# A change to a kernel

A Trainium2 kernel in raw Bass. Each change is traced through the code before it is run; then its result is given, and at the end why.

## The inputs

From the reference program:

~~~python
D_MODEL = 1024
BATCH = 1
SEQ = 2048
DEPTH = 1
DEC_BATCH = 8
DEC_SEQ = 16
PAST_LEN = 512
CHUNK = 64
D_MIX = 2 * D_MODEL
D_SSM = D_MIX // 2
SSD_HEAD_DIM = 64
N_SSD_HEADS = D_SSM // SSD_HEAD_DIM
N_SSD_GROUPS = 2
D_STATE = 128
CONV_W = 4
CONV_DIM = D_SSM + 2 * N_SSD_GROUPS * D_STATE
D_ATT = D_MIX - D_SSM
ATT_HEAD_DIM = 128
N_ATT_HEADS = D_ATT // ATT_HEAD_DIM
N_KV_HEADS = 2
IDX_HEADS = 8
IDX_DIM = 64
TOPK_MAX = 256
Q_BLOCK = 128
ALPHA = (2.0 * DEPTH) ** 0.25
BETA = (8.0 * DEPTH) ** -0.25
LN_EPS = 1e-5
RMS_EPS = 1e-5
SPLITS = (D_SSM,
          CONV_DIM,
          N_SSD_HEADS,
          N_ATT_HEADS * ATT_HEAD_DIM,
          N_KV_HEADS * ATT_HEAD_DIM,
          N_KV_HEADS * ATT_HEAD_DIM,
          D_ATT,
          IDX_HEADS * IDX_DIM,
          IDX_DIM,
          IDX_HEADS)
D_IN = sum(SPLITS)
kernel_name = 'hybrid_ssd_dsa_streaming_step'
F32 = jnp.float32
_drawn_inputs = setup_inputs
def setup_inputs(seed: int = 0) -> dict:
    key = jax.random.key(seed)
    ks = jax.random.split(key, 18)
    nrm = jax.random.normal
    dt0 = jnp.exp(jax.random.uniform(ks[9], (N_SSD_HEADS,), minval=math.log(1e-3), maxval=math.log(1e-1)))
    return {
        'x_prompt': nrm(ks[0], (BATCH, SEQ, D_MODEL), F32),
        'x_sample': nrm(ks[1], (DEC_BATCH, DEC_SEQ, D_MODEL), F32),
        'cache_k': nrm(ks[2], (DEC_BATCH, PAST_LEN, N_KV_HEADS, ATT_HEAD_DIM), F32),
        'cache_v': nrm(ks[3], (DEC_BATCH, PAST_LEN, N_KV_HEADS, ATT_HEAD_DIM), F32),
        'cache_kidx': nrm(ks[4], (DEC_BATCH, PAST_LEN, IDX_DIM), F32),
        'state_ssm': 0.1 * nrm(ks[5], (DEC_BATCH, N_SSD_HEADS, SSD_HEAD_DIM, D_STATE), F32),
        'state_conv': nrm(ks[6], (DEC_BATCH, CONV_W - 1, CONV_DIM), F32),
        'w_in': nrm(ks[7], (D_MODEL, D_IN), F32) * D_MODEL ** -0.5,
        'conv_w': nrm(ks[8], (CONV_W, CONV_DIM), F32) * CONV_W ** -0.5,
        'conv_b': 0.01 * nrm(ks[10], (CONV_DIM,), F32),
        'dt_bias': dt0 + jnp.log(-jnp.expm1(-dt0)),
        'a_log': jnp.log(jax.random.uniform(ks[11], (N_SSD_HEADS,), minval=1.0, maxval=16.0)),
        'd_skip': 1.0 + 0.1 * nrm(ks[12], (N_SSD_HEADS,), F32),
        'ssd_norm_w': 1.0 + 0.1 * nrm(ks[13], (D_SSM,), F32),
        'w_out': nrm(ks[14], (D_MIX, D_MODEL), F32) * (D_MIX ** -0.5) * BETA,
        'ln_g': 1.0 + 0.1 * nrm(ks[15], (D_MODEL,), F32),
        'ln_b': 0.01 * nrm(ks[16], (D_MODEL,), F32),
    }
def setup_inputs(seed=0):
    import zlib
    import numpy as np
    out = dict(_drawn_inputs(seed))
    spreads = {}
    factors = {'conv_b': 3.419, 'd_skip': 2.823, 'ln_b': 5.74}
    for name, (base, spread) in spreads.items():
        noise = np.random.default_rng([zlib.crc32(name.encode()), seed]).standard_normal(out[name].shape)
        drawn = base * np.exp(spread * noise) if base else spread * noise
        out[name] = __import__('jax').numpy.asarray(drawn.astype(out[name].dtype))
    for name, factor in factors.items():
        out[name] = (out[name] * factor).astype(out[name].dtype)
    return out
~~~

## The kernel

This version passes the check below. Parts that the changes do not touch are left out, as marked.

~~~python
from contextlib import ExitStack
import numpy as np
import concourse.bass as bass
from concourse import mybir
from concourse.alu_op_type import AluOpType as ALU
F32 = mybir.dt.float32
BF16 = mybir.dt.bfloat16
I32 = mybir.dt.int32
F32R = mybir.dt.float32r
ACT = mybir.ActivationFunctionType
P = 128
D = 1024
SEQ = 2048
NB, NT = 8, 16
PAST = 512
CHUNK = 64
H, HP, NS = 16, 64, 128
DS = H * HP
CONVC = DS + 4 * NS
AH, HD, KVG = 8, 128, 2
IH, ID = 8, 64
TOPK = 256
TOPK_S = (PAST + NT) // 4
LS = PAST + NT
ALPHA = 2.0 ** 0.25
SLOPES = [2.0 ** (-8.0 * h / AH) for h in range(1, AH + 1)]
EPS = 1e-5
BIG = 1e30
FLOOR = -3e38
KT = D // P
TILES = SEQ // P
ST = TILES
TOK = SEQ + P
# ... lines 34 to 38 left out
SEL0 = TOPK // P
SEL = [ST] + list(range(SEL0, TILES))
def keys_of(t):
    return LS if t == ST else P * (t + 1)
SOFF = {}
# ... lines 44 to 58 left out
def conv_tile(dve, v, rp, rs, acc, par, last3, conv, n):
    wgt = [par[:, NB * 3 + j:NB * 3 + j + 1] for j in range(4)]
    bias = par[:, NB * 3 + 4:NB * 3 + 5]
# ... lines 62 to 74 left out
def wait(eng, sem, value):
    if value > 0:
        eng.wait_ge(sem, value)
SBUF_END = 229344
class Build:
    def __init__(self, nc, ins, outs):
        self.nc, self.ins = nc, ins
# ... lines 82 to 90 left out
        self.v_p, self.v_s = (a.rearrange("b s g d -> (b s) (g d)") for a in (self.v_p, self.v_s))
        self.ki_p, self.ki_s = self.ki_p.rearrange("b s d -> (b s) d"), self.ki_s.rearrange("b s d -> (b s) d")
        self.featT = nc.dram_tensor("featT", [22, P, TOK], F32).ap()
# ... lines 94 to 96 left out
        self.y_ssd = nc.dram_tensor("y_ssd", [TOK, DS], F32).ap()
# ... lines 98 to 100 left out
    def map(self, stage, offset):
        nc, at = self.nc, [offset]
        def place(name, shape, dt=F32):
            n = int(np.prod(shape[1:])) * (2 if dt in (BF16, mybir.dt.int16) else 4)
            t = nc.alloc_sbuf_tensor_at(f"{stage}_{name}", shape, dt, offset=self.base + at[0])
            at[0] += -(-n // 32) * 32
            assert self.base + at[0] <= SBUF_END, (stage, name, at[0])
            place.end = at[0]
            return t
        return place
# ... lines 111 to 115 left out
    def sem(name):
        s = ctx.enter_context(nc.semaphore(name))
        ctx.callback(nc.gpsimd.sem_clear, s)
        return s
    return sem
def stage_index(nc, b):
    with ExitStack() as ctx:
        sem = semaphores(nc, ctx)
        PS, S = b.PS, b.S
        NW = 4 * P + ID + H + IH
# ... lines 126 to 134 left out
        own = []
# ... lines 136 to 139 left out
        raw = S[:, 0:KT * NW].rearrange("p (k c) -> p k c", c=NW)
# ... lines 141 to 156 left out
        c_in, raw_in, w_hi, w_lo = sem("c_in"), [sem(f"raw_in{i}") for i in range(3)], sem("w_hi"), sem("w_lo")
# ... lines 158 to 165 left out
        proj, q_hi, q_lo = sem("proj"), sem("q_hi"), sem("q_lo")
        k_raw, k_hi, k_lo = sem("k_raw"), sem("k_hi"), sem("k_lo")
# ... lines 168 to 224 left out
        with nc.Block() as block:
# ... lines 226 to 289 left out
            def _(pe):
                mm = nc.tensor.matmul
# ... lines 292 to 374 left out
            def _(act):
                cp = nc.scalar.copy
# ... lines 377 to 426 left out
            def _(dve):
# ... lines 428 to 497 left out
                for t in range(SEL0, TILES):
                    end = SOFF[t] + keys_of(t)
                    v.memset(S[0:CHUNK, end - CHUNK:end], FLOOR)
def stage_project(nc, b):
    with ExitStack() as ctx:
        sem = semaphores(nc, ctx)
        PS, S = b.PS, b.S
        m = b.map("project", b.work)
        HALF = [(0, 9), (9, TILES + 1)]
        HW = 9 * P
        xp = [m("xh3", [P, KT, HW], F32R), m("xl3", [P, KT, HW], F32R)]
        raw = m("raw3", [P, 2, 4, 2 * P])
# ... lines 510 to 543 left out
        NF = len(fcols)
        cols = fcols + tcols
# ... lines 546 to 549 left out
        LATE = (len(cols) - NF) * (HALF[1][1] - HALF[1][0])
# ... lines 551 to 588 left out
        SUM = [SEL.index(t) for t in range(TILES - 1, 9, -1)]
# ... lines 590 to 592 left out
        PASSES, PASS_US = 33, 19.0
# ... lines 594 to 613 left out
        with nc.Block() as block:
# ... lines 615 to 673 left out
            def _(pe):
# ... lines 675 to 689 left out
                for blk in range(NBLK):
# ... lines 691 to 693 left out
                    while r < used[blk]:
                        _, n, kind, i, c0, w = outs[r]
                        own = hf * len(cols) + n
# ... lines 697 to 724 left out
            def _(act):
                def high(blk):
# ... lines 727 to 738 left out
                ac = nc.scalar.activation
# ... lines 740 to 749 left out
                for blk in range(NBLK):
                    while r < used[blk]:
# ... lines 752 to 754 left out
                        for q in range(q, q + sums_before[r]):
                            j, rows = SUM[q % len(SUM)], (junk, tie)[q % 2]
                            L, into = keys_of(SEL[j]), above if q // len(SUM) == PASSES - 1 else count
# ... lines 758 to 804 left out
            def _(dve):
# ... lines 806 to 809 left out
                def counts(n, against, op, into):
# ... lines 811 to 817 left out
                    def direct(i):
                        q, j = n * len(DIRECT) + i, DIRECT[i]
                        L = keys_of(SEL[j])
# ... lines 821 to 830 left out
                dt, NTL = b.dt, TILES + 1
# ... lines 832 to 883 left out
                for j in range(NSEL):
                    L = keys_of(SEL[j])
# ... lines 886 to 911 left out
def stage_ssd(nc, b):
    with ExitStack() as ctx:
        sem = semaphores(nc, ctx)
        sb = b.map("ssd", b.work)
        PS = b.PS
        NTL = TILES + 1
# ... lines 918 to 928 left out
        xw, xw_s, skip = sb("xw", [P, DS]), sb("xw_s", [P, DS]), sb("skip", [P, 2, DS])
        gz = sb("gate_and_g", [P, 4 * DS])
        zs = gz[:, 0:2 * DS].rearrange("p (s c) -> p s c", s=2)
        g = gz[:, 2 * DS:].rearrange("p (s c) -> p s c", s=2)
# ... lines 933 to 935 left out
        identb, laterb = sb("identb", [P, P], BF16), sb("laterb", [P, 2, P], BF16)
        sq = sb("sq", [P, DS // 2])
# ... lines 938 to 943 stand in the diff
        aexp = sb("aexp", [P, DS])
        btok_s = sb("btok_s", [P, 2, NS])
        ends = sb("ends", [27, 3, 512])
        sn = b.map("ssd_low", b.s_at)("sn", [P, 8, NB, NS])
        u_in, c_in, k_in = sem("u_in"), sem("c_in"), sem("k_in")
        x_in = [sem(f"x_in{i}") for i in range(3)]
        sn_in = [sem("sn_in0"), sem("sn_in1")]
        l_turned, l_out, l_st, bs_turned, bs_out = (sem("l_turned"), sem("l_out"), sem("l_st"), sem("bs_turned"),
# ... lines 952 to 957 left out
        yo_ready, yo_used, yd_ready, y_used = sem("yo_ready"), sem("yo_used"), sem("yd_ready"), sem("y_used")
        st_ready, s_new, s_scaled = sem("st_ready"), sem("s_new"), sem("s_scaled")
        ln_ready, xw_ready, sk_ready = sem("ln_ready"), sem("xw_ready"), sem("sk_ready")
        xws_ready = sem("xws_ready")
        y_skip, g_ready, norm = sem("y_skip"), sem("g_ready"), sem("norm")
        zs_in = [sem("zs_in0"), sem("zs_in1")]
        ys_st = [sem("ys_st0"), sem("ys_st1")]
        fin_turned, fin_out, out_st = sem("fin_turned"), sem("fin_out"), sem("out_st")
# ... lines 966 to 971 stand in the diff
            return slice(order[p] * P, (order[p] + 1) * P)
        def bc(ap, n):
            return ap.unsqueeze(2).to_broadcast([P, ap.shape[1], n])
        def heads(ap):
            return ap.rearrange("p (h c) -> p h c", c=HP)
        with nc.Block() as block:
            @block.sync
            def _(sp):
                sp.dma_start(upto[:], b.ins["c_upto"]).then_inc(u_in, 16)
                def load_x(p):
                    wait(sp, y_skip, p - 2)
                    sp.dma_start(x[:, p % 3, :], b.x_tok[own(p), :]).then_inc(x_in[p % 3], 16)
                def load_state(k):
                    sp.dma_start(sn[:, :, k, :], b.ins["state_ssm"].rearrange(
                        "b (q r) p n -> (r p) q b n", r=2)[:, :, k]).then_inc(sn_in[k % 2], 16)
# ... lines 987 to 992 stand in the diff
                load_state(1)
                load_x(0)
                sp.dma_start(dsk[:, :], b.ins["d_skip"].partition_broadcast(P)).then_inc(k_in, 16)
# ... lines 996 to 1000 left out
                for i in range(3):
                    sp.wait_ge(l_out, i + 1)
                    cols = slice(512 * i, 512 * (i + 1))
                    sp.dma_start(b.conv_p.rearrange("b j c -> (b j) c")[:, cols], ends[0:3, i, :]).then_inc(l_st, 16)
                    sp.dma_start(b.conv_s.rearrange("b j c -> (b j) c")[:, cols], ends[3:27, i, :]).then_inc(l_st, 16)
                sp.wait_ge(at_ready, 2)
                load_gate(0)
                for p in range(NTL):
# ... lines 1009 to 1015 stand in the diff
                        q = p - 2
# ... lines 1017 to 1028 stand in the diff
                mm = nc.tensor.matmul
                def head(p):
                    t, cols = order[p], own(p)
                    v = int(t == ST)
                    wait(pe, m_ready, 2 * p)
                    mm(PS[:, 6, 0:H], upto[:, v, :], a[:, t, :], start=True, stop=True)
# ... lines 1035 to 1159 left out
            def _(act):
                ac = nc.scalar.activation
                def factors(p):
# ... lines 1163 to 1169 left out
                    ac(ex[:, p % 3, :], e3[:, p % 3, :], ACT.Exp).then_inc(ex_ready, 1)
                    wait(act, st_ready, p - 2)
                    nc.scalar.copy(btok[:, p % 2], PS[:, 7, 0:2 * NS].rearrange("p (g n) -> p g n", g=2)
                                   ).then_inc(bt_out, 1)
                def decays(p):
                    for gr in range(2):
                        act.wait_ge(seg_done, 2 * p + gr + 1)
                        ac(seg[:, p % 2, gr], seg[:, p % 2, gr], ACT.Exp).then_inc(dec_ready, 1)
# ... lines 1178 to 1183 stand in the diff
                def skipped(p):
                    act.wait_ge(x_in[p % 3], 16 * (p // 3 + 1))
                    wait(act, y_skip, p - 1)
                    for h in range(H):
                        cols = slice(h * HP, (h + 1) * HP)
                        last = ac(skip[:, p % 2, cols], x[:, p % 3, cols], ACT.Copy, scale=dsk[:, h:h + 1])
                    last.then_inc(sk_ready, 1)
# ... lines 1191 to 1195 left out
                ac(ln_dt, ln_dt, ACT.Ln).then_inc(ln_ready, 1)
# ... lines 1197 to 1200 left out
                nc.scalar.copy(btok_s[:], PS[:, 5, 0:2 * NS].rearrange("p (g n) -> p g n", g=2)).then_inc(bs_out, 1)
# ... lines 1202 to 1214 left out
                for p in range(NTL):
                    if p + 1 < NTL:
                        decays(p + 1)
                    if p:
                        squares(p - 1)
                    if p + 2 < NTL:
# ... lines 1221 to 1231 stand in the diff
                v.memset(a3, 0.0).then_inc(a_zero, 1)
                dve.wait_ge(a_zero, 1)
                for c in (0, 64, 96):
                    v.tensor_copy(a3[:, :, c:c + H], a[:, :, :]).then_inc(a_thrice, 1)
                v.memset(b.eps[:, :], EPS)
                v.memset(St[:, :], 0.0).then_inc(s_new, 1)
                v.tensor_copy(identb[:, :], b.ident[:, :]).then_inc(picked, 1)
                v.tensor_tensor(pick1[:, :], b.ident[:, 0:H], b.ident[:, 64:64 + H], ALU.add).then_inc(picked, 1)
                dve.wait_ge(picked, 2)
                v.tensor_tensor(pick1[:, :], pick1[:, :], b.ident[:, 96:96 + H], ALU.add).then_inc(picked, 1)
                dve.wait_ge(picked, 3)
                v.tensor_copy(pick[:], pick1[:, :].unsqueeze(2).to_broadcast([P, H, P])).then_inc(picked, 1)
                def parts(pairs, n):
                    for sums, r, l in pairs:
                        v.tensor_copy(r, sums).then_inc(split, 1)
                    for i, (sums, r, l) in enumerate(pairs):
                        dve.wait_ge(split, n + i + 1)
                        v.tensor_tensor(l[64:P], sums[64:P], r[64:P], ALU.subtract).then_inc(split, 1)
# ... lines 1250 to 1257 left out
                own_s, low, high = slice(SEQ, TOK), slice(0, 8 * P), slice(8 * P, SEQ)
# ... lines 1259 to 1294 left out
                for p in range(NTL):
# ... lines 1296 to 1310 left out
                    v.tensor_tensor(g[:, s, :], g[:, s, :], PS[:, 2:4, :].rearrange("p a c -> p (a c)"), ALU.add
                                    ).then_inc(y_used, 1)
                    if 1 <= p <= 8:
# ... lines 1314 to 1316 left out
                        for k in range(NB):
                            v.scalar_tensor_tensor(sn[:, q, k, :], sn[:, q, k, :], decS[:, q, k:k + 1],
                                                   PS[:, k // 4, (k % 4) * NS:(k % 4 + 1) * NS],
                                                   ALU.mult, ALU.add).then_inc(new_done, 1)
                    if p:
                        dve.wait_ge(st_ready, p)
                        dve.wait_ge(s_scaled, p)
                        v.tensor_tensor(St[:, :], St[:, :], PS[:, 4:6, :].rearrange("p a c -> p (a c)"), ALU.add
# ... lines 1325 to 1330 stand in the diff
                last.then_inc(fin_out, 1)
            @block.gpsimd
            def _(pool):
                gp = nc.gpsimd
                gp.memset(cpad[:], 0.0).then_inc(pad, 1)
# ... lines 1336 to 1341 left out
                gp.tensor_copy(heads(aexp[:, :]), bc(a[:, ST, :], HP)).then_inc(pad, 1)
                pool.wait_ge(bs_out, 1)
                pool.wait_ge(c_in, 16 * 3)
                for gr in range(2):
                    gp.tensor_tensor(bseq[:, gr], btok_s[:, gr, :].unsqueeze(1).to_broadcast([P, NB, NS]),
                                     seq[:, :].unsqueeze(2).to_broadcast([P, NB, NS]), ALU.mult).then_inc(pad, 1)
                for p in range(NTL):
# ... lines 1349 to 1352 left out
                    gp.tensor_tensor(heads(dst[:, :]), heads(x[:, p % 3, :]), bc(ex[:, p % 3, 0:H], HP), ALU.mult
                                     ).then_inc(signal, 1)
                    if p:
                        pool.wait_ge(yo_ready, p + 1)
                        pool.wait_ge(s_new, p)
                        gp.tensor_tensor(heads(St[:, :]), heads(St[:, :]), bc(ex[:, p % 3, 2 * H:3 * H], HP), ALU.mult
# ... lines 1359 to 1368 stand in the diff
        PS = b.PS
        m = b.map("attend", b.dw_at)
        kp = [m("kh", [P, KVG, SEQ], F32R), m("kl", [P, KVG, SEQ], F32R)]
        vp = [m("vh", [P, TILES, KVG * HD], F32R), m("vl", [P, TILES, KVG * HD], F32R)]
        NSLOT = 8
        lg = m("lg", [P, NSLOT, SEQ])
# ... lines 1375 to 1394 stand in the diff
        za_in = [sem("za_in0"), sem("za_in1")]
# ... lines 1396 to 1402 left out
        halves = [pieces(keys_of(t), 1024) for t in range(TILES)]
        half0, block0 = [0], [0]
        for n in range(NU):
            for _ in range(GH):
                half0.append(half0[-1] + len(halves[tile_of[n]]))
            block0.append(block0[-1] + tile_of[n] + 1)
# ... lines 1409 to 1415 stand in the diff
                        ] if n < NU else []
            for hc, i in pieces_of(0):
                piece(hc, i)
            for hc in range(GH):
                exps(hc)
# ... lines 1421 to 1444 left out
        t_at = b.dw_at
        KEYS, VALS, LOGITS, LOW = 0, 32768, 65536, 98304
# ... lines 1447 to 1453 stand in the diff
        cuts = even_pieces(LS)
        CW = cuts[0][1]
        m = at("sample_values", KEYS)
        vraw = m("vraw", [P, 2, NKB, KVG * HD])
        svp = [m("vh", [P, 2, NKB, KVG * HD], F32R), m("vl", [P, 2, NKB, KVG * HD], F32R)]
# ... lines 1459 to 1487 left out
        rstd = m("rstd", [P, 1])
        smx, snm, srs, sri = (m(n, [P, NB]) for n in ("row_max", "row_nmax", "row_sum", "row_inv"))
        NTL = TILES + 1
# ... lines 1491 to 1511 left out
            sem("s_lg_ready"), sem("s_max_ready"), sem("s_nm_ready"), sem("s_p_ready"))
# ... lines 1513 to 1519 stand in the diff
        nw_turned, nw_out = sem("nw_turned"), sem("nw_out")
# ... lines 1521 to 1523 left out
        def y_pieces(t):
            return [slice(0, D)] if t < NTL - 1 else [slice(0, D // 2), slice(D // 2, D)]
# ... lines 1526 to 1529 left out
        with nc.Block() as block:
            @block.sync
# ... lines 1532 to 1547 stand in the diff
                    sp.dma_start(mask[:, t % 2, 0:keys_of(t)], b.masks[:, SOFF[t]:SOFF[t] + keys_of(t)]
# ... lines 1549 to 1555 stand in the diff
                    t, g = n // KVG, n % KVG
                    return a[t * P:(t + 1) * P, g * GH * HD:(g + 1) * GH * HD]
# ... lines 1558 to 1571 stand in the diff
                def load_keys(s):
                    wait(sp, s_k_turned, KVG * (s - 1))
# ... lines 1574 to 1625 left out
                def load_mix(t):
                    own = slice(t * P, (t + 1) * P)
# ... lines 1628 to 1683 left out
                sp.dma_start(lnb[:, :], b.ins["ln_b"].partition_broadcast(P)).then_inc(ln_in, 16)
                for t in range(NTL):
# ... lines 1686 to 1691 left out
                    if t + 5 < NTL:
                        load_mix(t + 5)
                for i in range(3):
                    sp.wait_ge(y_st[i], 16 * sum(len(y_pieces(t)) for t in range(i, NTL, 3)))
# ... lines 1696 to 1707 stand in the diff
                    if t >= SEL0:
# ... lines 1709 to 1715 stand in the diff
                    nc.gpsimd.memset(vraw[:, :, NKB - 1, :], 0.0).then_inc(s_zero, 1)
                    for x in range(2):
# ... lines 1718 to 1721 left out
                def sample_q():
# ... lines 1723 to 1730 left out
                    for g in range(KVG):
                        pool.wait_ge(s_q_hi, g + 1)
                        nc.gpsimd.tensor_tensor(part(1, g), group(g), part(0, g), ALU.subtract).then_inc(s_q_lo, 1)
                def sample_table():
                    nc.gpsimd.tensor_copy(sident[:, :], b.ident[:, :]).then_inc(s_table, 1)
# ... lines 1736 to 1742 left out
                def new_keys(s):
                    own = slice(s * NT, (s + 1) * NT)
                    wait(pool, s_lg_ready, s - 1)
                    nc.gpsimd.tensor_copy(skp[0][:, :, s % 2, PAST:LS], skn[:, :, own]).then_inc(s_new_hi, 1)
                    pool.wait_ge(s_new_hi, s + 1)
# ... lines 1748 to 1758 stand in the diff
                    if n % 2 and (n + 3) // 2 < TILES:
# ... lines 1760 to 1776 left out
                nc.gpsimd.tensor_tensor(satt[:], satt[:], sza[:], ALU.mult).then_inc(s_gated, 1)
# ... lines 1778 to 1789 stand in the diff
                    if hc % (4 * AH) == 0 and i == 0:
                        pe.wait_ge(kv_lo, 4 * (hc // (4 * AH)) + 2)
                    if j == 0 and i == 0:
                        pe.wait_ge(q_lo, n + 1)
# ... lines 1794 to 1841 left out
                def logits(s):
# ... lines 1843 to 1845 left out
                    for out, (c0, w) in zip(both, cuts):
# ... lines 1847 to 1851 left out
                        end = c0 + w == LS
# ... lines 1853 to 1954 left out
            @block.scalar
# ... lines 1956 to 1964 stand in the diff
                def piece(hc, i):
                    if hc == 0:
                        for part in range(4):
                            key_value(0, part)
                def exps(hc):
                    t = hc // AH
                    L, s, m = keys_of(t), hc % NSLOT, hc % (3 * GH)
                    act.wait_ge(nm_ready, hc + 1)
                    wait(act, normed, hc // GH - 2)
                    nc.scalar.activation(lg[:, s, 0:L], lg[:, s, 0:L], ACT.Exp, bias=nm[:, m:m + 1],
                                         scale=slope(hc), accum_out=rs[:, m:m + 1]).then_inc(p_ready, 1)
                def block(n, kb):
# ... lines 1977 to 1979 left out
                    cp(pt[0][:, c % 3].rearrange("p h c -> p (h c)"), PS[:, PT_BANK[c % 3], :]).then_inc(pt_hi, 1)
# ... lines 1981 to 1998 left out
                def row_out(j):
# ... lines 2000 to 2002 left out
                    cp(krow[:, j % 2, 0:w], PS[:, 7, 0:w]).then_inc(s_kr_out, 1)
                def w_high(k):
# ... lines 2005 to 2007 left out
                    cp(w_part(0, k), w_raw(k)).then_inc(w_hi, 1)
                def high(t):
                    wait(act, proj, 2 * (t - 1))
                    for j in range(4):
                        act.wait_ge(turned, 4 * t + j + 1)
                        if j >= 2:
                            last = cp(mp[0][:, t % 2, 4 * j:4 * j + 4, :].rearrange("p k c -> p (k c)"), PS[:, j, :])
                        else:
                            for i in range(4):
                                k = 4 * j + i
# ... lines 2018 to 2023 stand in the diff
                values_high(0)
                for s in range(NB):
# ... lines 2026 to 2031 left out
                    nc.scalar.activation(slg[:, s % 2, 0:LS].rearrange("p (i c) -> p i c", c=CW), both, ACT.Exp,
                                         bias=snm[:, s:s + 1], accum_out=srs[:, s:s + 1]).then_inc(s_p_ready, 1)
# ... lines 2034 to 2036 left out
                    cp(spt[0][:, :], PS[:, 4:6, :].rearrange("p a c -> p (a c)")[:, 0:LP]).then_inc(s_pt_hi, 1)
# ... lines 2038 to 2047 left out
                for t in range(NTL):
                    if 3 <= t + 1 < NTL:
                        high(t + 1)
                    act.wait_ge(ln, 4 * t + 3)
                    nc.scalar.activation(rstd[:, :], mv[:, 1:2], ACT.Ln, bias=b.eps[:, :]).then_inc(rstd_ready, 1)
                    act.wait_ge(rstd_ready, 2 * t + 1)
                    nc.scalar.activation(rstd[:, :], rstd[:, :], ACT.Exp, scale=-0.5).then_inc(rstd_ready, 1)
# ... lines 2055 to 2082 stand in the diff
                        v.tensor_tensor(vp[1][:, t:t + 2, :], v_raw(j, i - KVG), vp[0][:, t:t + 2, :], ALU.subtract
                                        ).then_inc(kv_lo, 1)
                def piece(hc, i):
                    t, s = hc // AH, hc % (3 * GH)
                    if hc == 0:
# ... lines 2088 to 2092 left out
                    k = half0[hc] + i
                    dve.wait_ge(lg_ready, k + 1)
                    if i:
                        dve.wait_ge(lg_used, k)
                    elif hc >= 3 * GH:
# ... lines 2098 to 2103 stand in the diff
                                           op1=ALU.max, accum_out=mx[:, s:s + 1]).then_inc(lg_used, 1)
                    if i == len(halves[t]) - 1:
                        dve.wait_ge(lg_used, half0[hc + 1])
                        v.tensor_scalar(nm[:, s:s + 1], mx[:, s:s + 1], -slope(hc), None, ALU.mult).then_inc(nm_ready, 1)
                def block(n, kb):
                    c = block0[n] + kb
                    dve.wait_ge(pt_hi, c + 1)
                    v.tensor_tensor(pt[1][:, c % 3].rearrange("p h c -> p (h c)"), PS[:, PT_BANK[c % 3], :],
                                    pt[0][:, c % 3].rearrange("p h c -> p (h c)"), ALU.subtract).then_inc(pt_lo, 1)
# ... lines 2113 to 2115 left out
                def back(n):
                    r, s = GH * (n % 3), n % 2
                    v.reciprocal(ri[:, r:r + GH], rs[:, r:r + GH]).then_inc(ri_done, 1)
# ... lines 2119 to 2137 left out
                def norm(s):
# ... lines 2139 to 2151 left out
                def scale(t):
# ... lines 2153 to 2175 left out
                for s in range(NB):
# ... lines 2177 to 2180 left out
                    v.tensor_scalar(snm[:, s:s + 1], smx[:, s:s + 1], -1.0, None, ALU.mult).then_inc(s_nm_ready, 1)
                    if s + 1 < NB:
                        keys_low(s + 1)
                    if s:
                        norm(s - 1)
                    dve.wait_ge(s_p_ready, s + 1)
                    dve.wait_ge(s_pt_hi, s + 1)
                    v.tensor_tensor(spt[1][:, :], PS[:, 4:6, :].rearrange("p a c -> p (a c)")[:, 0:LP], spt[0][:, :],
                                    ALU.subtract).then_inc(s_pt_lo, 1)
# ... lines 2190 to 2195 stand in the diff
                low(0)
                norm(NB - 1)
# ... lines 2198 to 2203 left out
                dve.wait_ge(ln_in, 32)
# ... lines 2205 to 2230 left out
def build(nc, ins, outs):
    b = Build(nc, ins, outs)
    with ExitStack() as ctx:
        b.PS = ctx.enter_context(nc.psum_tensor("PS", [P, 8, 512], F32))
        keep = b.map("all", 0)
        b.ident = keep("ident", [P, P])
        b.eps = keep("eps", [P, 1])
        b.rstd = keep("rstd", [P, TILES + 1, 2])
        b.dw_at = keep.end
# ... lines 2240 to 2243 left out
        b.S = keep("S", [P, SALL])
        b.BC = b.S[:, (SALL + 1) // 2:(SALL + 1) // 2 + 4 * TOK].rearrange("p (f c) -> p f c", f=4)
        b.s_end = keep.end
        b.par = keep("par", [P, CONVC // P, CONV_ROWS])
        b.par_end = keep.end
# ... lines 2249 to 2254 stand in the diff
        stage_tail(nc, b)
_INS = ['x_prompt', 'x_sample', 'cache_k', 'cache_v', 'cache_kidx', 'state_ssm', 'state_conv', 'w_in', 'conv_w',
        'conv_b', 'dt_bias', 'a_log', 'd_skip', 'ssd_norm_w', 'w_out', 'ln_g', 'ln_b']
_OUTS = [(1, SEQ, D), (NB, NT, D), (1, SEQ, KVG, HD), (1, SEQ, KVG, HD), (1, SEQ, ID), (1, H, HP, NS), (1, 3, CONVC),
         (NB, NT, KVG, HD), (NB, NT, KVG, HD), (NB, NT, ID), (NB, H, HP, NS), (NB, 3, CONVC)]
def constants():
# ... lines 2261 to 2269 left out
    ahead = np.maximum(i[None, :] - i[:, None], 0)
# ... lines 2271 to 2286 left out
    arrays, ins = {}, {}
    for name, a in [(n, np.ascontiguousarray(inputs[n])) for n in _INS] + list(constants().items()):
        arrays[f"in_{name}"] = a
        ins[name] = nc.dram_tensor(f"in_{name}", a.shape, mybir.dt.from_np(a.dtype), kind="ExternalInput").ap()
# ... lines 2291 to 2294 left out
~~~

## The check

Each version is built for the chip and then run in the instruction-level simulator with its race detector on. The run must end, and the outputs must be finite and agree with the reference within bounds. A version can fail by a data race, a semaphore race, a deadlock, NaN or inf, wrong values, a read of memory that it has not written, or a refusal by the build. The simulator fills memory that was never written with NaN and refuses most reads of bytes that still belong to an earlier tile.

## Change 1, to the kernel above

~~~diff
--- before.py
+++ after.py
@@ -938,6 +938,7 @@
         St = sb("St", [P, DS])
         decS = sb("decS", [P, 8, NB])
         fin = seg[:, (NTL - 2) % 2, 0].rearrange("p h c -> p (h c)")
+        PRE = 10
         x = sb("x", [P, 3, DS])
         sT = sb("sT", [P, 2, DS])
         cpad, bseq = sb("cpad", [P, 2, NB, P]), sb("bseq", [P, 2, NB, NS])
@@ -966,6 +967,7 @@
         pad = sem("pad")
         s_turned, s_out = sem("s_turned"), sem("s_out")
         dS_ready, dS_exp = sem("dS_ready"), sem("dS_exp")
+        t_in, pre_in, dist_sum, g_late = sem("t_in"), sem("pre_in"), sem("dist_sum"), sem("g_late")
         new_ready, new_done = sem("new_ready"), sem("new_done")
         order = [ST] + list(range(TILES))
         def own(p):
@@ -987,6 +989,20 @@
                 def load_gate(p):
                     wait(sp, g_ready, p - 1)
                     sp.dma_start(zs[:, p % 2, :], b.gate_s[own(p), :]).then_inc(zs_in[p % 2], 16)
+                def load_ahead():
+                    sp.wait_ge(l_st, 16 * 6)
+                    sp.dma_start(b.dist[:, :], b.ins["c_pos"][0].partition_broadcast(P)).then_inc(t_in, 16)
+                    sp.dma_start(b.dist_low[:, :], b.ins["c_pos"][1].partition_broadcast(P)).then_inc(t_in, 16)
+                    sp.dma_start(b.own_pos[:, :], b.ins["c_slope"][2, 0, 0, :].unsqueeze(1)).then_inc(t_in, 16)
+                    for i, raw in ((0, b.qraw[:]), (1, b.qraw_1)):
+                        sp.dma_start(raw, b.featT[12 + 4 * i:16 + 4 * i, :, 0:P].rearrange("h p c -> p h c")
+                                     ).then_inc(pre_in, 16)
+                    for i in range(2):
+                        sp.dma_start(b.kv0[:, i, :], b.featT[20 + i, :, 0:512]).then_inc(pre_in, 16)
+                    for i in range(2):
+                        sp.dma_start(b.kv0[:, 2 + i, :].rearrange("p (t c) -> p t c", t=2),
+                                     b.v_p[2 * i * P:(2 * i + 2) * P, :].rearrange("(t p) c -> p t c", p=P)
+                                     ).then_inc(pre_in, 16)
                 load_state(0)
                 for dst, src in ((later, "c_later"), (all_, "c_all"), (seq, "c_seq")):
                     sp.dma_start(dst[:], b.ins[src]).then_inc(c_in, 16)
@@ -1009,7 +1025,10 @@
                     if p + 1 < NTL:
                         load_gate(p + 1)
                     sp.wait_ge(g_ready, p + 1)
-                    sp.dma_start(b.y_ssd[own(p), :], g[:, p % 2, :]).then_inc(ys_st[p % 2], 16)
+                    if p == NTL - 1:
+                        sp.wait_ge(g_late, 2)
+                    sp.dma_start(b.y_ssd[own(p), :], g[:, p % 2, :]
+                                 ).then_inc(ys_st[p % 2] if p < NTL - 1 else b.y_last, 16)
                     if p + 3 < NTL:
                         load_x(p + 3)
                     if 2 <= p < 10:
@@ -1017,12 +1036,14 @@
                         sp.wait_ge(new_done, 8 * (q + 1))
                         sp.dma_start(b.ssm_s.rearrange("b (q r) p n -> (r p) q b n", r=2)[:, q], sn[:, q]
                                      ).then_inc(out_st, 16)
+                    if p == PRE:
+                        load_ahead()
                 sp.wait_ge(fin_out, 1)
                 sp.dma_start(b.ssm_p.rearrange("b (q r) p n -> (r p) (b q) n", r=2),
-                             fin.rearrange("p (q n) -> p q n", n=NS)).then_inc(out_st, 16)
-                sp.wait_ge(out_st, 16 * 9)
-                sp.wait_ge(l_st, 16 * 6)
-                sp.wait_ge(ys_st[0], 16 * 9)
+                             fin.rearrange("p (q n) -> p q n", n=NS)).then_inc(b.fin_st, 16)
+                sp.wait_ge(out_st, 16 * 8)
+                sp.wait_ge(pre_in, 16 * 6)
+                sp.wait_ge(ys_st[0], 16 * 8)
                 sp.wait_ge(ys_st[1], 16 * 8)
             @block.tensor
             def _(pe):
@@ -1178,6 +1199,8 @@
                 def squares(p):
                     act.wait_ge(g_ready, p + 1)
                     for gr in range(2):
+                        if p == NTL - 1 and gr == 1:
+                            act.wait_ge(g_late, 2)
                         wait(act, norm, 2 * p + gr)
                         ac(sq[:, :], g[:, p % 2, gr * 512:(gr + 1) * 512], ACT.Square,
                            accum_out=b.rstd[:, order[p], gr:gr + 1]).then_inc(norm, 1)
@@ -1221,11 +1244,10 @@
                         factors(p + 2)
                     if p + 1 < NTL:
                         skipped(p + 1)
+                    if p == PRE + 3:
+                        act.wait_ge(dist_sum, 3)
+                        ac(b.dist[:, :], b.dist[:, :], ACT.Abs)
                 squares(NTL - 1)
-                act.wait_ge(norm, 2 * NTL)
-                ac(b.rstd[:], b.rstd[:], ACT.Ln, scale=2.0 / DS, bias=b.eps[:, :]).then_inc(norm, 1)
-                act.wait_ge(norm, 2 * NTL + 1)
-                ac(b.rstd[:], b.rstd[:], ACT.Exp, scale=-0.5).then_inc(norm, 1)
             @block.vector
             def _(dve):
                 v = nc.vector
@@ -1325,6 +1347,27 @@
                                         ).then_inc(s_new, 1)
                     if p + 2 < NTL:
                         cums(p + 2)
+                    if p == PRE + 1:
+                        v.memset(b.mask01[:], 0.0).then_inc(dist_sum, 1)
+                        dve.wait_ge(dist_sum, 1)
+                        for t in range(SEL0):
+                            e = t * P + keys_of(t)
+                            v.memset(b.mask01[0:CHUNK, e - CHUNK:e], -BIG)
+                        dve.wait_ge(t_in, 48)
+                        v.tensor_scalar(b.own_pos[:, :], b.own_pos[:, :], 1.0 / SLOPES[0], None, ALU.mult
+                                        ).then_inc(dist_sum, 1)
+                    if p == PRE + 2:
+                        dve.wait_ge(dist_sum, 2)
+                        v.scalar_tensor_tensor(b.dist[:, :], b.dist[:, :], b.own_pos[:, :], b.dist_low[:, :],
+                                               ALU.add, ALU.add).then_inc(dist_sum, 1)
+                    if p == NTL - 1:
+                        high = slice(512, DS)
+                        dve.wait_ge(sk_ready, p + 1)
+                        dve.wait_ge(y_used, p + 1)
+                        v.tensor_tensor(g[:, s, high], g[:, s, high], skip[:, s, high], ALU.add).then_inc(g_late, 1)
+                        dve.wait_ge(g_late, 1)
+                        dve.wait_ge(zs_in[s], 16 * (p // 2 + 1))
+                        v.tensor_tensor(g[:, s, high], g[:, s, high], zs[:, s, high], ALU.mult).then_inc(g_late, 1)
                 dve.wait_ge(fin_turned, 1)
                 for j in range(2):
                     last = v.tensor_copy(fin[:, j * 512:(j + 1) * 512], PS[:, j, :])
@@ -1359,10 +1402,13 @@
                                          ).then_inc(s_scaled, 1)
                     pool.wait_ge(sk_ready, p + 1)
                     pool.wait_ge(y_used, p + 1)
-                    gp.tensor_tensor(g[:, p % 2, :], g[:, p % 2, :], skip[:, p % 2, :], ALU.add).then_inc(y_skip, 1)
+                    own_cols = slice(0, DS if p < NTL - 1 else 512)
+                    gp.tensor_tensor(g[:, p % 2, own_cols], g[:, p % 2, own_cols], skip[:, p % 2, own_cols], ALU.add
+                                     ).then_inc(y_skip, 1)
                     pool.wait_ge(y_skip, p + 1)
                     pool.wait_ge(zs_in[p % 2], 16 * (p // 2 + 1))
-                    gp.tensor_tensor(g[:, p % 2, :], g[:, p % 2, :], zs[:, p % 2, :], ALU.mult).then_inc(g_ready, 1)
+                    gp.tensor_tensor(g[:, p % 2, own_cols], g[:, p % 2, own_cols], zs[:, p % 2, own_cols], ALU.mult
+                                     ).then_inc(g_ready, 1)
 def stage_tail(nc, b):
     with ExitStack() as ctx:
         sem = semaphores(nc, ctx)
@@ -1375,20 +1421,16 @@
         pt = [m("pth", [P, 3, 4, P], F32R), m("ptl", [P, 3, 4, P], F32R)]
         PT_BANK = (4, 5, 7)
         GH = AH // KVG
-        qraw = m("qraw", [P, GH, P])
+        qraw = b.qraw
         qp = [m("qh", [P, 2, GH, P], F32R), m("ql", [P, 2, GH, P], F32R)]
         za, att = m("za", [P, 2, GH * HD]), m("att", [P, 2, GH * HD])
         oT = m("oT", [P, 512])
-        bias = m("bias", [P, 2, SEQ])
-        ndist = m("ndist", [P, SEQ])
-        mask = m("mask", [P, 2, SEQ], BF16)
-        mask01 = m("mask01", [P, 3 * P], BF16)
-        pos, half, near = m("pos", [P, SEQ], BF16), m("half", [P, P], BF16), m("near", [P, P], BF16)
-        identb = m("identb", [P, P], BF16)
+        assert m.end <= b.ahead_at
+        bias, dist, mask, mask01 = b.bias, b.dist, b.mask, b.mask01
+        m = b.map("attend_small", b.ahead_end)
         mx, nm, rs, ri = (m(n, [P, 3 * GH]) for n in ("mx", "nm", "rs", "ri"))
         attend_end = m.end
-        c_in, c_zero, c_cast = sem("c_in"), sem("c_zero"), sem("c_cast")
-        d_ready, d_out, low_mask, biased = sem("d_ready"), sem("d_out"), sem("low_mask"), sem("biased")
+        biased = sem("biased")
         mask_in = [sem("mask_in0"), sem("mask_in1")]
         kv_in, kv_hi, kv_lo = [sem(f"kv_in{j}") for j in range(TILES // 4)], sem("kv_hi"), sem("kv_lo")
         q_in, q_hi, q_lo = sem("q_in"), sem("q_hi"), sem("q_lo")
@@ -1409,7 +1451,10 @@
         def slope(hc):
             return SLOPES[hc // GH % KVG * GH + hc % GH]
         def v_raw(j, i):
-            return lg[:, 2 + i, 512 * j:512 * (j + 1)].rearrange("p (t c) -> p t c", c=KVG * HD)
+            raw = lg[:, 2 + i, 512 * j:512 * (j + 1)] if j else b.kv0[:, 2 + i, :]
+            return raw.rearrange("p (t c) -> p t c", c=KVG * HD)
+        def k_raw(j, g):
+            return lg[:, g, 512 * j:512 * (j + 1)] if j else b.kv0[:, g, :]
         def schedule(piece, exps, block, product, out, back):
             def pieces_of(n):
                 return [(hc, i) for hc in range(GH * n, GH * (n + 1)) for i in range(len(halves[tile_of[n]]))
@@ -1447,7 +1492,7 @@
         PROBS, TURNED, BIAS, TABLE, LATE, FREE = 131072, 147456, 163840, 196608, 204800, 208896
         def at(stage, o):
             return b.map(stage, t_at + o)
-        assert attend_end <= t_at + LATE
+        assert attend_end <= t_at + FREE
         NKB = PAST // P + 1
         LP = NKB * P
         NR = (TILES + 2) // 2
@@ -1513,7 +1558,7 @@
         s_pt_turned, s_pt_hi, s_pt_lo = sem("s_pt_turned"), sem("s_pt_hi"), sem("s_pt_lo")
         s_o_ready, s_ri_done, s_normed, s_gated, s_att_st = (
             sem("s_o_ready"), sem("s_ri_done"), sem("s_normed"), sem("s_gated"), sem("s_att_st"))
-        n_in, ln_in = sem("n_in"), sem("ln_in")
+        n_in, ln_in, row_factor = sem("n_in"), sem("ln_in"), sem("row_factor")
         w_in = [sem(f"w_in{i}") for i in range(3)]
         w_hi, w_lo = sem("w_hi"), sem("w_lo")
         mix_in, x_in = [sem(f"mix_in{i}") for i in range(3)], [sem(f"x_in{i}") for i in range(3)]
@@ -1532,16 +1577,12 @@
             def _(sp):
                 def load_kv(j):
                     for g in range(KVG):
-                        sp.dma_start(lg[:, g, 512 * j:512 * (j + 1)], b.featT[20 + g, :, 512 * j:512 * (j + 1)]
+                        sp.dma_start(k_raw(j, g), b.featT[20 + g, :, 512 * j:512 * (j + 1)]
                                      ).then_inc(kv_in[j], 16)
                     for i in range(2):
                         sp.dma_start(v_raw(j, i),
                                      b.v_p[(4 * j + 2 * i) * P:(4 * j + 2 * i + 2) * P, :].rearrange(
                                          "(t p) c -> p t c", p=P)).then_inc(kv_in[j], 16)
-                load_kv(0)
-                sp.dma_start(lg[0:3, 4, 0:SEQ], b.ins["c_pos"]).then_inc(c_in, 16)
-                sp.dma_start(lg[0:3, 5, 0:P], b.ins["c_slope"][:, 0, 0, :]).then_inc(c_in, 16)
-                sp.dma_start(lg[:, 5, P:2 * P], b.ins["c_near"][:, 0, :]).then_inc(c_in, 16)
                 def load_mask(t):
                     if t >= 4:
                         sp.wait_ge(biased, t - 1)
@@ -1549,7 +1590,7 @@
                                  ).then_inc(mask_in[t % 2], 16)
                 def load_q(n):
                     t, g = n // KVG, n % KVG
-                    wait(sp, q_lo, n)
+                    sp.wait_ge(q_lo, 1 if n == 2 else n)
                     sp.dma_start(qraw[:], b.featT[12 + GH * g:12 + GH * (g + 1), :, t * P:(t + 1) * P].rearrange(
                         "h p c -> p h c")).then_inc(q_in, 16)
                 def rows(a, n):
@@ -1558,14 +1599,14 @@
                 def load_gate(n):
                     wait(sp, att_ready, n - 1)
                     sp.dma_start(za[:, n % 2, :], rows(b.gate_a, n)).then_inc(za_in[n % 2], 16)
-                load_q(0)
-                load_q(1)
+                load_gate(0)
                 load_mask(2)
                 load_mask(3)
+                load_q(2)
+                load_gate(1)
+                sp.wait_ge(b.fin_st, 16)
+                sp.wait_ge(b.y_last, 16)
                 load_kv(1)
-                load_gate(0)
-                load_gate(1)
-                load_q(2)
                 load_kv(2)
                 load_kv(3)
                 sp.dma_start(nrow[:, :], b.ins["ssd_norm_w"].rearrange("(k p) -> k p", p=P)).then_inc(n_in, 16)
@@ -1696,12 +1737,13 @@
             @block.gpsimd
             def _(pool):
                 def parts(n):
-                    pool.wait_ge(q_in, 16 * (n + 1))
+                    raw = b.qraw_1 if n == 1 else qraw[:]
                     if n >= 2:
+                        pool.wait_ge(q_in, 16 * (n - 1))
                         pool.wait_ge(lg_ready, half0[GH * (n - 1)])
-                    nc.gpsimd.tensor_copy(qp[0][:, n % 2], qraw[:]).then_inc(q_hi, 1)
+                    nc.gpsimd.tensor_copy(qp[0][:, n % 2], raw).then_inc(q_hi, 1)
                     pool.wait_ge(q_hi, n + 1)
-                    nc.gpsimd.tensor_tensor(qp[1][:, n % 2], qraw[:], qp[0][:, n % 2], ALU.subtract
+                    nc.gpsimd.tensor_tensor(qp[1][:, n % 2], raw, qp[0][:, n % 2], ALU.subtract
                                             ).then_inc(q_lo, 1)
                 def make_bias(t):
                     L = keys_of(t)
@@ -1709,7 +1751,8 @@
                         pool.wait_ge(mask_in[t % 2], 16 * (t // 2))
                         pool.wait_ge(lg_used, half0[AH * (t - 1)])
                     m01 = mask01[:, t * P:t * P + L] if t < SEL0 else mask[:, t % 2, 0:L]
-                    nc.gpsimd.tensor_tensor(bias[:, t % 2, 0:L], ndist[:, SEQ - L:], m01, ALU.add).then_inc(biased, 1)
+                    nc.gpsimd.tensor_tensor(bias[:, t % 2, 0:L], m01, dist[:, SEQ - L:], ALU.subtract
+                                            ).then_inc(biased, 1)
                 def prepare():
                     pool.wait_ge(lg_used, half0[-1])
                     pool.wait_ge(pt_ready, block0[NU - 1])
@@ -1748,11 +1791,9 @@
                     nc.gpsimd.tensor_tensor(skp[1][:, :, s % 2, PAST:LS], skn[:, :, own],
                                             skp[0][:, :, s % 2, PAST:LS], ALU.subtract).then_inc(s_new_lo, 1)
                 parts(0)
-                pool.wait_ge(low_mask, 2)
-                pool.wait_ge(d_out, 1)
                 make_bias(0)
+                parts(1)
                 make_bias(1)
-                parts(1)
                 for n in range(NU):
                     if n + 2 < NU:
                         parts(n + 2)
@@ -1778,12 +1819,6 @@
             @block.tensor
             def _(pe):
                 mm = nc.tensor.matmul
-                pe.wait_ge(c_cast, 4)
-                for e in range(4):
-                    last = mm(PS[:, e, :], half[:, :], pos[:, e * 512:(e + 1) * 512], start=True, stop=(e < 3))
-                last = mm(PS[:, 3, 512 - P:], identb[:, :], near[:, :], start=False, stop=True)
-                last.then_inc(d_ready, 1)
-                pe.wait_ge(d_out, 1)
                 def piece(hc, i):
                     n, j = hc // GH, hc % GH
                     t, g = n // KVG, n % KVG
@@ -1956,9 +1991,10 @@
             def _(act):
                 cp = nc.scalar.copy
                 def key_value(j, i):
-                    act.wait_ge(kv_in[j], 64)
+                    if j:
+                        act.wait_ge(kv_in[j], 64)
                     if i < KVG:
-                        cp(kp[0][:, i, 512 * j:512 * (j + 1)], lg[:, i, 512 * j:512 * (j + 1)]).then_inc(kv_hi, 1)
+                        cp(kp[0][:, i, 512 * j:512 * (j + 1)], k_raw(j, i)).then_inc(kv_hi, 1)
                     else:
                         t = 4 * j + 2 * (i - KVG)
                         cp(vp[0][:, t:t + 2, :], v_raw(j, i - KVG)).then_inc(kv_hi, 1)
@@ -2018,6 +2054,10 @@
                                 last = nc.scalar.activation(mp[0][:, t % 2, k, :], PS[:, j, i * P:(i + 1) * P],
                                                             ACT.Copy, scale=nw[:, k:k + 1])
                         last.then_inc(m_hi, 1)
+                nc.scalar.activation(b.rstd[:], b.rstd[:], ACT.Ln, scale=2.0 / DS, bias=b.eps[:, :]
+                                     ).then_inc(row_factor, 1)
+                act.wait_ge(row_factor, 1)
+                nc.scalar.activation(b.rstd[:], b.rstd[:], ACT.Exp, scale=-0.5).then_inc(row_factor, 1)
                 keys_high(0)
                 act.wait_ge(nw_turned, 1)
                 cp(nw[:, :], PS[:, 7, 0:DS // P]).then_inc(nw_out, 1)
@@ -2055,28 +2095,11 @@
             @block.vector
             def _(dve):
                 v = nc.vector
-                v.memset(pos[:], 0.0)
-                v.memset(half[:], 0.0).then_inc(c_zero, 1)
-                v.memset(mask01[:], 0.0).then_inc(low_mask, 1)
-                dve.wait_ge(low_mask, 1)
-                for t in range(SEL0):
-                    e = t * P + keys_of(t)
-                    last = v.memset(mask01[0:CHUNK, e - CHUNK:e], -BIG)
-                last.then_inc(low_mask, 1)
-                dve.wait_ge(c_in, 48)
-                dve.wait_ge(c_zero, 1)
-                v.tensor_copy(pos[0:3, :], lg[0:3, 4, 0:SEQ]).then_inc(c_cast, 1)
-                v.tensor_copy(half[0:3, :], lg[0:3, 5, 0:P]).then_inc(c_cast, 1)
-                v.tensor_copy(near[:, :], lg[:, 5, P:2 * P]).then_inc(c_cast, 1)
-                v.tensor_copy(identb[:, :], b.ident[:, :]).then_inc(c_cast, 1)
-                dve.wait_ge(d_ready, 1)
-                v.tensor_scalar(ndist[:, :], PS[:, 0:4, :].rearrange("p a c -> p (a c)"), 1.0 / SLOPES[0], None,
-                                ALU.mult).then_inc(d_out, 1)
                 def key_value(j, i):
                     dve.wait_ge(kv_hi, 4 * j + i + 1)
                     if i < KVG:
                         cols = slice(512 * j, 512 * (j + 1))
-                        v.tensor_tensor(kp[1][:, i, cols], lg[:, i, cols], kp[0][:, i, cols], ALU.subtract
+                        v.tensor_tensor(kp[1][:, i, cols], k_raw(j, i), kp[0][:, i, cols], ALU.subtract
                                         ).then_inc(kv_lo, 1)
                     else:
                         t = 4 * j + 2 * (i - KVG)
@@ -2098,6 +2121,9 @@
                         dve.wait_ge(p_ready, hc - 3 * GH + 1)
                         dve.wait_ge(nm_ready, hc - 3 * GH + 1)
                     dve.wait_ge(biased, t + 1)
+                    if hc == 0:
+                        dve.wait_ge(b.fin_st, 16)
+                        dve.wait_ge(b.y_last, 16)
                     src = PS[:, 2 * (k % 2):2 * (k % 2) + 2, :].rearrange("p a c -> p (a c)")[:, 0:w]
                     v.tensor_tensor_reduce(out=lg[:, hc % NSLOT, c0:c0 + w], in0=src, in1=bias[:, t % 2, c0:c0 + w],
                                            scale=1.0, scalar=mx[:, s:s + 1] if i else -3e38, op0=ALU.add,
@@ -2190,6 +2216,8 @@
                     if s + 1 < NB:
                         values_low(s + 1)
                     w_low(s)
+                    if s == 4:
+                        dve.wait_ge(row_factor, 2)
                     if s in (4, 5):
                         scale(s - 4)
                 dve.wait_ge(nw_out, 1)
@@ -2249,6 +2277,19 @@
         b.last3 = keep("last3", [P, CONVC // P, 3 * (NB + 1)])
         b.a = keep("a", [P, TILES + 1, H])
         b.work = keep.end
+        b.y_last, b.fin_st = nc.alloc_semaphore(name="y_last"), nc.alloc_semaphore(name="fin_st")
+        b.ahead_at = b.dw_at + 163840
+        ahead = b.map("ahead", b.ahead_at)
+        b.bias = ahead("bias", [P, 2, SEQ])
+        b.dist = ahead("dist", [P, SEQ])
+        b.dist_low = b.map("ahead_low", ahead.end)("dist_low", [P, SEQ])
+        b.mask = ahead("mask", [P, 2, SEQ], BF16)
+        b.mask01 = ahead("mask01", [P, 3 * P], BF16)
+        b.own_pos = ahead("own_pos", [P, 1])
+        b.qraw = ahead("qraw", [P, 4, P])
+        b.kv0 = ahead("kv0", [P, 4, 512])
+        b.ahead_end = ahead.end
+        b.qraw_1 = b.bias[:, 0, SEQ // 2:SEQ // 2 + 4 * P].rearrange("p (h c) -> p h c", c=P)
         stage_index(nc, b)
         stage_project(nc, b)
         stage_ssd(nc, b)
~~~

### Trace

1. Hunks in order.
   - ssd: `PRE`; semaphores `t_in, pre_in, dist_sum, g_late`.
   - SP: `load_ahead` fills `dist`, `dist_low`, `own_pos`, `qraw`, `qraw_1`, `kv0`. The last `y_ssd` store signals `b.y_last`, the `fin` store `b.fin_st`, and the closing counts change.
   - ACT: `squares(16)` waits `g_late`; `Abs` at p=13; the rstd Ln/Exp pair moves to the tail.
   - DVE: `mask01`, `own_pos` and `dist` are computed; at p=16 it does the high half of g. Pool does the low half.
   - Tail: `ahead` buffers replace bias/ndist/mask/mask01/qraw; the distance matmuls and casts go; the assert is loosened to `FREE`; waits on `b.fin_st` and `b.y_last` are added; `row_factor` is added.
   - build: the `ahead` map and two kept semaphores.

2. SP counts. `ys_st[0]` gets p=0,2,...,14, which is 8 stores; the wait is 16*8. `ys_st[1]` gets p=1,...,15, also 8. `out_st` gets q=0..7, 8 stores, against `16 * 8`. `pre_in` gets two q, two k and two v transfers: 6, against `16 * 6`. `l_st` 96 is now waited for in `load_ahead`. All agree with full completion, as the Trainium skill's DMA page requires.

3. `dist_sum`. At p=11 the `mask01` memset makes 1 and DVE waits for it; after `t_in` 48 (three DMAs) the own_pos scaling makes 2. At p=12 DVE waits for 2, and the in-place add makes 3. At p=13 ACT waits for 3 and runs `Abs`. No cycle: SP issues `load_ahead` at its p=10 after `g_ready` 11, and DVE's p=11 work follows its signals for p=10. SP needs nothing from DVE's p=11 tail to reach that point.

4. `Abs` has no increment, and Pool reads `dist` in the tail. A Block boundary lies between. The closing `v.memset(S[0:CHUNK, end - CHUNK:end], FLOOR)` of stage_index has no increment either, and `counts` in the next stage reads S; the old last Exp on rstd reached the tail unwaited. The boundary carries both, so it should carry this.

5. Last trip, p=16, s=0. Pool handles columns 0..511 and raises `y_skip` and `g_ready` to 17. DVE handles 512..1023: it waits `sk_ready` 17, `y_used` 17, then `g_late` 1 and `zs_in[0]` 144. The gate loads in slot 0 number 9, so 144 is right. SP waits `g_late` 2 before the store, and ACT waits for it before the second square. Rebinding `high` happens where `cums(p + 2)` is no longer called (16+2 ≥ 17), and the printed tail uses only `fin`. Halves are disjoint.

6. Is the distance the same? Before, the matmul gave slope*(high+low)+own, plus the near correction, divided by `SLOPES[0]`. Now `own_pos` is row 2 divided by `SLOPES[0]`, added to both position rows, and the absolute value is subtracted. For past keys the old value is the negative distance; `ahead` corrects future ones to the same sign. This agrees if the first two slope rows are `SLOPES[0]` and the third position row is one; the constants are left out. `own_pos` [128,1] fp32 is a legal pointer scalar.

7. Layout of `ahead`, in bytes from its start: bias 0..16384, dist to 24576, mask to 32768 (dist_low takes exactly these 8192), mask01 to 33536, own_pos to 33568, qraw to 35616, kv0 to 43808. It starts at dw_at+163840, so it ends at 207648; four 64-byte vectors give 207904, under `FREE` 208896. The attend map before it ends at 161792, so `m.end <= b.ahead_at` holds.

8. Does `ahead` hit live ssd buffers? The tail of the ssd map is x 12288, sT 8192, cpad 8192, bseq 8192, aexp 4096, btok_s 1024, ends 6144. x stays live to p=16. Its offset depends on left-out allocations. SP at p=10 has seen `new_done` 64 and `l_st` 96, which cover bseq and ends for its DMAs. The `mask01` memset on DVE comes before `dve.wait_ge(t_in, 48)`, so it does not inherit the `l_st` wait. If mask01 lay on `ends`, the `l_st` wait would not order the conv-end stores before it. That needs x to start about 8.5 to 15 KB below `ahead_at`; the printed lines do not fix it. This stays an open risk.

9. Stores in flight across the boundary. `fin` reads seg; the last store reads g slot 0. The tail writes `kp`/`vp` at 0..65536 from dw_at, below `b.work` because S alone is 70208 bytes. lg, 65536..131072, is guarded: SP waits both semaphores before `load_kv(1)`, and DVE before its first lg write at hc=0. ACT's pt follows that write. qp and za start at 143360, apparently above g, since xw, skip and gz come early in the map.

10. q loads. `parts(0)` reads qraw and `parts(1)` reads `qraw_1`, both filled under `pre_in`. `load_q(2)` waits `q_lo` 1, after qraw's last reader; `parts(2)` waits `q_in` 16. `load_q(3)` waits `q_lo` 3, and `parts(3)` waits 32. `qraw_1` sits in bias slot 0, columns 1024..1535; `make_bias(0)` writes 0..127 and slot 0 passes 1024 only at t=8, long after.

11. kv0: ACT skips `kv_in[0]`, whose loads are gone; `pre_in` 96 closed them. `kv_in[1]` still gets four transfers, 64. lg columns 512 and up are untouched by t=0. `load_mask(2)` overwrites dist_low, dead after p=12. The removed `pe.wait_ge(d_out, 1)` guarded PSUM banks 0..3 against a reader that is also removed.

12. The loosened assert: mx, nm, rs and ri now sit in 207648..207904, above `LATE` 204800. What the sample part places at `LATE`, and when it is written, is left out. kv0 also reaches there, but dies after `key_value(0)`.

13. rstd: ACT raises `row_factor` to 2, and DVE waits for it at s=4 before `scale(0)`. `load_mix` reads y_ssd behind SP's `b.y_last` wait. No cycle: ACT's pair needs only its own semaphore.

14. Every printed count and order closes. The open places are the unseen ssd offset under mask01 and the unseen use of `LATE`; either could be a data race. The riskiest new access is the lg write over fin and g, closed by `dve.wait_ge(b.fin_st, 16)` and `dve.wait_ge(b.y_last, 16)`. The forecast is a pass, with a race as the main alternative.

Verdict before the run: it passes the check (chance of passing: 60 in 100).

### Result

The version passed the check.

## Why change 1 passed

A near version failed with a data race:

~~~text
RaceCondition: Single-core race (core 0)
READ(ssd_gate_and_g_16172) without proper synchronization with prior op WRITE(ssd_gate_and_g_16172) which is DVE instruction #1544, but this READ is only synchronized with DVE instructions through #1543.
Prior Instruction I-18765 : DVE TensorTensor wait:S[yd_ready]>=34 out=[dt.float32@ssd_gate_and_g_16172_set+2048:[[4096, 128], [1, 1024]]] in=[dt.float32@ssd_gate_and_g_16172_set+2048:[[4096, 128], [1, 1024]], dt.float32@PS_set+1024:[[4096, 128], [1, 1024]]] op=AluOpType.add  update:S[y_used]++1
[cut]
~~~

From that version to this one:

~~~diff
--- before.py
+++ after.py
@@ -1364,4 +1364,5 @@
                         high = slice(512, DS)
                         dve.wait_ge(sk_ready, p + 1)
+                        dve.wait_ge(y_used, p + 1)
                         v.tensor_tensor(g[:, s, high], g[:, s, high], skip[:, s, high], ALU.add).then_inc(g_late, 1)
                         dve.wait_ge(g_late, 1)
~~~

The easiest place to break is the last trip, p = 16, where DVE takes over the columns `slice(512, DS)` from Pool. Just before, DVE itself writes all of slot 0 of `g` in the add that reads `PS[:, 2:4, :]` and signals `y_used`. The new add reads half of those bytes on the same engine. `dve.wait_ge(y_used, p + 1)` makes DVE wait for its own write to complete.

The near version lacks only that line. Its message names the prior write: DVE instruction #1544, `wait:S[yd_ready]>=34`, `update:S[y_used]++1`, all 1024 columns. 34 is 2·17, so this is p = 16. The cut message does not name the unsynchronised READ, but the one line that differs stands directly before the high-half add, so that add is the READ. `dve.wait_ge(sk_ready, p + 1)` covers ScalarE's `skip`, not DVE's write.

The deciding rule is in the message and in the Trainium skill's Vector engine page: queue order and DRAIN do not make a same-engine read after write safe. That page also measured that one intervening DVE op removed the stale read, and the `St` add stands between here. Harm on a chip from the near version is therefore unclear (not run).

The next pair, add then multiply, is closed by `dve.wait_ge(g_late, 1)`. Pool's half is disjoint.

The trace in hindsight. The forecast was right. Step 5 decides it: it lists `y_used` 17 and `g_late` 1, and 144 for the gate is right (nine loads in slot 0). It never says that `y_used` guards DVE's own preceding write, and step 14 ranks another access as the riskiest, so the real risk was only partly closed. 

Step 4 rested on analogy with passing code. Step 6 rested on unseen constants, steps 8 and 12 on unseen layout, and step 9 on "apparently above g". The pass settles, for the checker only, the doubt about `mask01` over `ends`, the use of `LATE`, and the distance values.

To carry over. When an elementwise step moves from Pool onto the DVE that produced its input, check that a wait that covers the producer's write, or an explicit drain, still stands before the read; DVE queue order is not enough.
